# A change to a kernel

A Trainium2 kernel in raw Bass. Each change is traced through the code before it is run; then its result is given, and at the end why.

## The inputs

From the reference program:

~~~python
D_MODEL = 1024
BATCH = 1
SEQ = 1024
DEPTH = 2
DEC_BATCH = 8
DEC_SEQ = 8
PAST_LEN = 1024
PAGE_SIZE = 128
HEAD_DIM = 64
NSA_HEADS = 8
NSA_KV_HEADS = 2
NSA_GROUP = NSA_HEADS // NSA_KV_HEADS
NSA_WIDTH = NSA_HEADS * HEAD_DIM
KV_WIDTH = NSA_KV_HEADS * HEAD_DIM
NSA_COLS = NSA_WIDTH + 6 * KV_WIDTH + 3 * NSA_HEADS
RWKV_HEADS = 8
RWKV_WIDTH = RWKV_HEADS * HEAD_DIM
MIX_WIDTH = NSA_WIDTH + RWKV_WIDTH
DECAY_LORA = 64
ICLR_LORA = 64
GATE_LORA = 128
RW_COLS = 3 * RWKV_WIDTH + DECAY_LORA + ICLR_LORA + GATE_LORA
RW_SPLITS = (RWKV_WIDTH, RWKV_WIDTH + DECAY_LORA, 2 * RWKV_WIDTH + DECAY_LORA,
             3 * RWKV_WIDTH + DECAY_LORA, 3 * RWKV_WIDTH + DECAY_LORA + ICLR_LORA)
IN_COLS = NSA_COLS + RW_COLS
CMP_BLOCK = 32
CMP_STRIDE = 16
CMP_HIDDEN = 256
SEL_BLOCK = 64
SEL_TOPK = 8
N_LOCAL_BLOCKS = 2
WINDOW = 256
QUERY_BLOCK = 128
D_FF = 2752
CONV_WIDTH = 3
ROPE_THETA = 10000.0
NORM_EPS = 1e-6
GN_EPS = 64e-5
NEG_BIG = -1e30
~~~

The reference program's inputs, by name, type and shape:

~~~text
x_prompt: float32 [1, 1024, 1024]
x_sample: float32 [8, 8, 1024]
cache_kv: float32 [2, 80, 128, 4, 2, 64]
page_table: int32 [8, 8]
state_win: float32 [2, 8, 256, 2, 2, 64]
state_wkv: float32 [2, 8, 8, 64, 64]
state_shift: float32 [2, 8, 1792]
state_conv: float32 [2, 8, 2, 2752]
norm_mix: float32 [2, 1024]
w_in: float32 [2, 1024, 3096]
cmp_pe: float32 [2, 2, 32, 64]
cmp_w1: float32 [2, 2, 2048, 256]
cmp_w2: float32 [2, 2, 256, 64]
rw_mu: float32 [2, 1792]
rw_w0: float32 [2, 512]
rw_w_b: float32 [2, 64, 512]
rw_a0: float32 [2, 512]
rw_a_b: float32 [2, 64, 512]
rw_g_b: float32 [2, 128, 512]
rw_k_k: float32 [2, 512]
rw_k_a: float32 [2, 512]
rw_r_k: float32 [2, 8, 64]
rw_gn_w: float32 [2, 512]
rw_gn_b: float32 [2, 512]
w_out: float32 [2, 1024, 1024]
norm_ffn: float32 [2, 1024]
ffn_w_gate: float32 [2, 1024, 2752]
ffn_w_up: float32 [2, 1024, 2752]
ffn_conv_w: float32 [2, 3, 2752]
ffn_conv_b: float32 [2, 2752]
ffn_w_down: float32 [2, 2752, 1024]
norm_final: float32 [1024]
~~~

## The kernel

This version passes the check below. Parts that the changes do not touch are left out, as marked.

~~~python
from contextlib import ExitStack, contextmanager
import itertools
import math
import numpy as np
import concourse.bass as bass
from concourse import mybir
F32 = mybir.dt.float32
F32R = mybir.dt.float32r
I32 = mybir.dt.int32
ALU = mybir.AluOpType
ACT = mybir.ActivationFunctionType
AX = mybir.AxisListType
# ... lines 13 to 31 left out
CH = 64
# ... lines 33 to 36 left out
BANK = 512
E05 = math.exp(-0.5)
_W = [("ident", P), ("ones", P), ("blk", P), ("gmask", P), ("gmask_s", P), ("lev", 6 * CH),
      ("restart", NT), ("cvalid", 8 * 64), ("cadd", 8 * 64), ("keep", 8 * 16), ("add", 8 * 16),
      ("causal", P), ("band", 384), ("low16", 256), ("low17", 289), ("swin", 264), ("snew", 8),
      ("skeep", 17), ("sadd", 17), ("hsel", 8), ("same", 64), ("seqt", NB * CH), ("seqp", NB), ("ident2", CH)]
# ... lines 43 to 47 left out
def constants():
# ... lines 49 to 54 left out
    put("ident", np.eye(P))
# ... lines 56 to 72 left out
    put("ident2", (p % 64)[:, None] == a[None, :])
# ... lines 74 to 120 left out
    for n, after in zip(nums, nums[1:] + [None]):
# ... lines 122 to 153 left out
def mid(ap, n):
    return ap.unsqueeze(1).to_broadcast([ap.shape[0], n, ap.shape[1]])
# ... lines 156 to 172 left out
def projections(nc, ps, cst, cbuf, ptab, carried, l, first, first_in, qT, ksT, kwT, vs, vw, gate, wend, kcz, vcz, A, O, X):
# ... lines 174 to 179 left out
    with Scope(nc) as sc, stage(nc, names) as (
# ... lines 181 to 356 left out
        def _(pool):
            def split_piece(j):
# ... lines 359 to 363 left out
                elif i == nf or i == nf + 1:
# ... lines 365 to 398 left out
        def nsa_tensor(pe):
            def turn(d):
# ... lines 401 to 408 left out
                for i in range(1 if n < 3 else 2):
                    mm = pe.transpose(ps[:, b + i * P:b + i * P + m], kvt[0:m, d % 3, i * P:(i + 1) * P], cst["ident"][0:m, 0:m])
# ... lines 411 to 452 left out
        def _(pe):
# ... lines 454 to 473 left out
            for b, (o, w) in zip(sum_banks, GROUPS):
                pe.matmul(ps[:, b * BANK:b * BANK + w], cst["ones"], rs[:, o:o + w], start=True, stop=True)
            for t in range(TT):
                w = tokens(t)
                m = pe.matmul(ps[0:w, 6 * BANK + 400 + t:6 * BANK + 401 + t], rs[:, t * P:t * P + w], cst["ones"][:, 0:1], start=True, stop=True)
# ... lines 479 to 608 left out
        def nsa_vector(dve):
            for s in range(NSA_STEPS):
                if s < len(NSA_GROUPS) * TT:
# ... lines 612 to 615 left out
                    x1, x2 = x[:, :, 0, :], x[:, :, 1, :]
# ... lines 617 to 620 left out
                    dve.tensor_tensor(ta, x1, cos, ALU.mult)
                    dve.tensor_tensor(tc, x2, sin, ALU.mult)
                    dve.tensor_tensor(td, x2, cos, ALU.mult)
                    dve.tensor_tensor(te, x1, sin, ALU.mult).then_inc(ta_done, 1)
                    dve.wait_ge(ta_done, s + 1)
                    dve.tensor_tensor(x1, ta, tc, ALU.subtract).then_inc(rotated, 1)
# ... lines 627 to 685 left out
        def _(dve):
            dve.memset(rs9[:, :], 1.0).then_inc(rs9_scaled, 1)
            dve.memset(pick[:, :], 0.0).then_inc(picked, 1)
            if l == 0:
                dve.wait_ge(g_in, 16)
                for k in range(KD):
# ... lines 692 to 696 left out
                    elif k > 1:
# ... lines 698 to 711 left out
            dve.tensor_copy(pick[:, 6:8], cst["blk"][:, 63:65]).then_inc(picked, 1)
# ... lines 713 to 718 left out
            for i, f in enumerate(F_ORDER):
# ... lines 720 to 748 left out
                if 3 <= i < 7:
                    for at in (0, 32, 64):
                        hp = i - 3
                        m = dve.tensor_copy(wide[hp][at:at + 8, :].rearrange("p (h c) -> p h c", c=HD), bc(cst["ident"][at:at + 8, at + 2 * hp:at + 2 * hp + 2], HD))
# ... lines 753 to 760 left out
    done = 0
    for i in range(1, SCAN_STEPS + 1):
        if i <= LEAD:
            next(chunk)
        next(scan)
        while done * (SCAN_STEPS - LEAD) < SAMPLE_STEPS * (i - LEAD):
            next(sample)
            done += 1
    assert next(scan, "end") == "end" and next(sample, "end") == "end" and next(chunk, "end") == "end"
def scan_with_samples(nc, ps, cst, l, first, first_in, early, early_in, rows_early_in, scan_kept, wend, kcz, vcz, qT, gate, ptab, A, O, X):
    HALF = (slice(0, 64), slice(64, 128))
# ... lines 772 to 801 stand in the diff
        base = nc.sbuf_base
        region = sc.sb("sc_region", [P, 13600])
        kvp2, kvc, kt, ksT, wT = sc.place(base, (("sa_kvp", [P, 2, 4, 1024]), ("sa_kvc", [P, 4, 4, P]), ("sa_kt", [P, 4, 8, 64]), ("sa_ksT", [P, 2, 512]), ("sa_wT", [P, 272])))
        (_, _, eG, eAT, eCT, eXX, eys, ep1, ebkr, eUV, eGV, eyo, eAM, eS8, emasks) = sc.place(base, (
            ("sc_arbk_at", [P, 4, 4, CH]), ("sc_vT_at", [P, 4, CH]), ("sc_G", [P, 2, 4, P]), ("sc_AT", [P, 4, CH]), ("sc_CT", [P, LEVELS, 4, CH]),
            ("sc_XX", [P, 2, 4, CH]), ("sc_ys", [P, 4, CH]), ("sc_p1", [P, 4, 64]), ("sc_bkr", [P, 4, P]), ("sc_UV", [P, 2, 4, 64]), ("sc_GV", [P, 2, 4, 64]),
            ("sc_yo", [P, 4, 64]), ("sc_AM", [P, 2, 4, NB, CH]), ("sc_S8", [P, 4, NB, 64]), ("sc_masks", [P, sum(w for _, w in parts)])))
        earbk, evT = first
        eUVm = eAM[:, :, :, :, :].rearrange("p a h n t -> p (a h n t)").rearrange("p (n e h d) -> p n e h d", n=NB, e=2, h=4)
        eoff, o = {}, 0
        for name, w in parts:
# ... lines 813 to 822 left out
        CT = sc.sb("rc_CT", [P, 2, 2, 4, CH])
        XX = sc.sb("rc_XX", [P, 2, 2, 4, CH])
# ... lines 825 to 830 left out
        S = sc.sb("rc_S", [P, 2, 4, 64])
        masks = sc.sb("rc_masks", [P, P + 6 * CH + CH])
        gmask, lev, ident2 = masks[:, 0:P], masks[:, P:P + 6 * CH], masks[:, P + 6 * CH:P + 7 * CH]
# ... lines 834 to 863 left out
        BA, BB, BC, BD = (b * BANK for b in range(4, 8))
        def load_pair(sp, p):
            u = p % 2
            for s in range(2):
                c = 2 * p + s
                sp.dma_start(arbk[:, u, s], arbk_d[c].rearrange("p h (a t) -> p h a t", a=4)).then_inc(rows_in[u], 16)
                sp.dma_start(vT[:, u, s], xmT[8:12, :, c * CH:(c + 1) * CH].rearrange("h p t -> p h t")).then_inc(rows_in[u], 16)
# ... lines 871 to 882 left out
        def chunk_sync(sp):
            sp.wait_ge(e_rows_copied, 1)
# ... lines 885 to 890 left out
            for e in range(2):
                sp.dma_start(yr_d[SEQ:NT, 256 * e:256 * e + 256], eyo[HALF[e]].rearrange("p h d -> p (h d)")).then_inc(e_kept, 16)
# ... lines 893 to 899 left out
        def chunk_tensor(pe):
            pe.wait_ge(first_in, 32 * (l + 1))
            for h in range(4):
                for e in range(2):
                    bk = earbk[HALF[e], h, 2:4, :].rearrange("p a t -> p (a t)")
                    ar = earbk[HALF[e], h, 0:2, :].rearrange("p a t -> p (a t)")
                    m = pe.matmul(ps[:, BA + e * BANK + h * P:BA + e * BANK + (h + 1) * P], bk, ar, start=True, stop=True)
            m.then_inc(e_gram, 1)
            for h in range(4):
                pe.transpose(ps[:, BC + h * P:BC + (h + 1) * P], earbk[:, h, 2:4, :].rearrange("p a t -> p (a t)"), cst["ident"])
            for h in range(4):
                for e in range(2):
                    o = BD + e * 256 + h * 64
# ... lines 913 to 923 stand in the diff
                    for which in range(2):
                        o = BB + which * 256 + h * 64
                        m = pe.matmul(ps[HALF[e], o:o + 64], eG[OTHER[e], e, h, 64 * which:64 * which + 64], eUV[OTHER[e], e, h, :], start=True, stop=True)
            m.then_inc(e_gv_done, 1)
            yield
            pe.wait_ge(e_state_in, 16)
            pe.wait_ge(e_am_ready, 1)
            for h in range(4):
                for e in range(2):
                    for n in range(NB):
                        m = pe.matmul(ps[HALF[e], BC + h * 64:BC + (h + 1) * 64], eAM[HALF[e], 0, h, n, :], eS8[HALF[e], h, n, :], start=(n == 0), stop=(n == NB - 1))
            m.then_inc(e_p1_done, 1)
            yield
            for n in range(1, LEVELS):
                pe.wait_ge(e_ct_ready, n + 1)
                pe.wait_ge(e_x_done, n)
                for h in range(4):
                    for e in range(2):
                        m = pe.matmul(ps[HALF[e], BA + h * 64:BA + (h + 1) * 64], eCT[HALF[e], n, h, :], eXX[HALF[e], 0, h, :], start=True, stop=True)
                m.then_inc(e_y_done, 1)
                yield
                pe.wait_ge(e_y_copied, n)
                if n == 1:
                    pe.wait_ge(e_x_made, 1)
# ... lines 948 to 955 stand in the diff
            pe.wait_ge(e_p1_copied, 1)
            pe.wait_ge(e_x_done, LEVELS)
            for h in range(4):
                for e in range(2):
                    m = pe.matmul(ps[HALF[e], BC + 256 + h * 64:BC + 320 + h * 64], eXX[HALF[e], 1, h, :], ep1[HALF[e], h, :], start=True, stop=True)
            m.then_inc(e_u_done, 1)
            yield
            pe.wait_ge(e_rm_ready, 1)
            pe.wait_ge(e_gv_copied, 1)
            pe.wait_ge(e_u_copied, 1)
            for h in range(4):
                for e in range(2):
                    o = ps[HALF[e], BB + h * 64:BB + (h + 1) * 64]
                    for n in range(NB):
                        pe.matmul(o, eAM[HALF[e], 1, h, n, :], eS8[HALF[e], h, n, :], start=(n == 0), stop=False)
                    m = pe.matmul(o, eG[HALF[e], e, h, 64:128], eUV[HALF[e], e, h, :], start=False, stop=True)
# ... lines 972 to 974 left out
            for h, b in enumerate((BA, BD, BC, BB)):
                if h == 3:
                    pe.wait_ge(e_out_copied, 1)
                for e in range(2):
                    m = pe.matmul(ps[HALF[e], b:b + BANK], ebkr[:, h, 64 * e:64 * e + 64], eUVm[:, :, e, h, :], start=True, stop=True)
                m.then_inc(e_st_done, 1)
            yield
        def chunk_scalar(act):
            act.wait_ge(e_rows, 1)
            for e in range(2):
                o = BD + e * 256
                act.copy(eUV[OTHER[e], e], ps[OTHER[e], o:o + 256].rearrange("p (h t) -> p h t", h=4))
            act.copy(ebkr[:, :, :], ps[:, BC:BC + BANK].rearrange("p (h t) -> p h t", h=4)).then_inc(e_rows_copied, 1)
            yield
            act.wait_ge(e_gv_done, 1)
            act.copy(eGV[:, :], ps[:, BB:BB + BANK].rearrange("p (w h t) -> p w h t", w=2, h=4)).then_inc(e_gv_copied, 1)
# ... lines 991 to 997 stand in the diff
                yield
                yield
            act.wait_ge(e_u_done, 1)
            for e in range(2):
                m = act.copy(eUV[HALF[e], e], ps[HALF[e], BC + 256:BC + BANK].rearrange("p (h t) -> p h t", h=4))
            m.then_inc(e_u_copied, 1)
            yield
            yield
            yield
        def chunk_pool(pool):
            pool.wait_ge(first_in, 32 * (l + 1))
            pool.wait_ge(e_masks_in, 32)
            seq = seqt.rearrange("p (b t) -> p b t", b=NB)
            for which, done in ((0, e_am_ready), (1, e_rm_ready)):
                for h in range(4):
                    m = pool.tensor_tensor(eAM[:, which, h], mid(earbk[:, h, which, :], NB), seq, ALU.mult)
# ... lines 1014 to 1023 left out
        def chunk_vector(dve):
            dve.memset(S[:, 0], 0.0).then_inc(zeroed, 1)
            dve.wait_ge(e_gmask_in, 16)
            dve.wait_ge(e_gram, 1)
            for e in range(2):
                dve.tensor_tensor(eG[:, e], ps[:, BA + e * BANK:BA + (e + 1) * BANK].rearrange("p (h t) -> p h t", h=4), mid(egmask, 4), ALU.mult).then_inc(e_masked, 1)
            dve.wait_ge(e_masked, 2)
            for e in range(2):
                m = dve.tensor_copy(eAT[HALF[e]], eG[HALF[e], e, :, 0:64])
            m.then_inc(e_at_ready, 1)
            dve.wait_ge(e_at_ready, 1)
            dve.wait_ge(masks_in, 48)
            for n in range(LEVELS):
                dve.tensor_tensor(eCT[:, n], eAT[:, :, :], mid(lev[:, n * CH:(n + 1) * CH], 4), ALU.mult).then_inc(e_ct_ready, 1)
# ... lines 1038 to 1045 stand in the diff
            dve.tensor_tensor(ep1[:, :, :], eGV[:, 0], ps[:, BC:BC + 256].rearrange("p (h t) -> p h t", h=4), ALU.add).then_inc(e_p1_copied, 1)
# ... lines 1047 to 1059 stand in the diff
            weigh(dve, 0, 14)
            dve.wait_ge(e_out_done, 1)
            dve.tensor_tensor(eyo[:, :, :], eGV[:, 1], ps[:, BB:BB + 256].rearrange("p (h t) -> p h t", h=4), ALU.add).then_inc(e_out_copied, 1)
            for n in (1, 2, 3, 5, 6, 7):
                m = dve.tensor_scalar(eUVm[:, n].rearrange("p e h d -> p (e h d)"), eUV[:, :].rearrange("p e h d -> p (e h d)"), seqp[:, n:n + 1], None, ALU.mult)
            m.then_inc(e_uvm_ready, 1)
            yield
            for h, b in enumerate((BA, BD, BC, BB)):
                dve.wait_ge(e_st_done, h + 1)
                dve.tensor_tensor(eS8[:, h], eS8[:, h], ps[:, b:b + BANK].rearrange("p (b t) -> p b t", b=NB), ALU.add).then_inc(e_s_added, 1)
                dve.wait_ge(e_s_added, h + 1)
                dve.tensor_tensor(eS8[:, h], eS8[:, h], bc(wend[:, h, NCH:NCH + NB], 64), ALU.mult).then_inc(e_s_ready, 1)
            yield
        def scan_sync(sp):
            for p in range(PAIRS):
                yield
                for s in range(2):
                    if s:
                        yield
                    sp.wait_ge(rows_copied, 2 * p + s + 1)
# ... lines 1080 to 1089 left out
                for s in range(2):
# ... lines 1091 to 1093 left out
                    for e in range(2):
                        sp.dma_start(yr_d[(2 * p + s) * CH:(2 * p + s + 1) * CH, 256 * e:256 * e + 256],
                                     yo[HALF[e], s].rearrange("p h d -> p (h d)")).then_inc(y_kept if p + 1 < PAIRS else scan_kept, 16)
                    yield
        def scan_tensor(pe):
            pe.wait_ge(zeroed, 1)
            for p in range(PAIRS):
                u = p % 2
                for s in range(2):
                    ab, tb, vb = 2 * s * BANK, (2 - 2 * s) * BANK, (3 - 2 * s) * BANK
                    if s == 0:
                        pe.wait_ge(rows_in[u], 64 * (p // 2 + 1))
# ... lines 1106 to 1109 left out
                    else:
                        pe.wait_ge(rows_copied, 2 * p + 1)
                    for h in range(4):
                        for e in range(2):
                            bk = arbk[HALF[e], u, s, h, 2:4, :].rearrange("p a t -> p (a t)")
                            ar = arbk[HALF[e], u, s, h, 0:2, :].rearrange("p a t -> p (a t)")
                            o = ab + e * BANK + h * P
                            m = pe.matmul(ps[:, o:o + P], bk, ar, start=True, stop=True)
                    m.then_inc(gram, 1)
                    if s:
                        pe.wait_ge(masked, 4 * p + 2)
                    elif p:
                        pe.wait_ge(s_ready, 2 * p)
                        pe.wait_ge(out_copied, 2 * p)
                    for h in range(4):
                        pe.transpose(ps[:, tb + h * P:tb + (h + 1) * P], arbk[:, u, s, h, 2:4, :].rearrange("p a t -> p (a t)"), cst["ident"])
                    for h in range(4):
                        for e in range(2):
                            o = vb + e * 256 + h * 64
                            m = pe.matmul(ps[OTHER[e], o:o + 64], vT[:, u, s, h, :], cst["ident"][:, 64 * e:64 * e + 64], start=True, stop=True)
                    m.then_inc(turned, 1)
                    yield
# ... lines 1132 to 1143 stand in the diff
                                o = (2 * s + 1) * BANK + which * 256 + h * 64
                                m = pe.matmul(ps[HALF[e], o:o + 64], G[OTHER[e], s, e, h, 64 * which:64 * which + 64], UV[OTHER[e], s, e, h, :], start=True, stop=True)
                    m.then_inc(gv_done, 1)
                yield
                for n in range(1, 6):
                    for s in range(2):
                        pe.wait_ge(ct_ready[s], 6 * p + n + 1)
                        pe.wait_ge(x_done[s], 6 * p + n)
                        for h in range(4):
                            for e in range(2):
                                o = 2 * s * BANK + h * 64
                                m = pe.matmul(ps[HALF[e], o:o + 64], CT[HALF[e], n % 2, s, h, :], XX[HALF[e], s, 0, h, :], start=True, stop=True)
                        m.then_inc(y_done[s], 1)
                    yield
                    for s in range(2):
                        pe.wait_ge(y_copied[s], 5 * p + n)
                        if n == 1:
                            pe.wait_ge(x1_made[s], p + 1)
                            pe.wait_ge(gv_copied, 2 * p + s + 1)
                        for h in range(4):
# ... lines 1164 to 1171 stand in the diff
                for s in range(2):
                    if p or s:
                        pe.wait_ge(s_ready, 2 * p + s)
                    for h in range(4):
                        for e in range(2):
                            m = pe.matmul(ps[HALF[e], h * 64:(h + 1) * 64], arbk[HALF[e], u, s, h, 0, :], S[HALF[e], s, h, :], start=True, stop=True)
                    m.then_inc(p1_done, 1)
                    yield
                    pe.wait_ge(p1_copied, 2 * p + s + 1)
                    pe.wait_ge(x_done[s], 6 * p + 6)
                    for h in range(4):
                        for e in range(2):
                            m = pe.matmul(ps[HALF[e], BANK + h * 64:BANK + (h + 1) * 64], XX[HALF[e], s, 1, h, :], p1[HALF[e], h, :], start=True, stop=True)
# ... lines 1185 to 1188 left out
                    for h in range(4):
                        for e in range(2):
                            m = pe.matmul(ps[HALF[e], 2 * BANK + h * 64:2 * BANK + (h + 1) * 64], bkr[:, s, h, 64 * e:64 * e + 64], UV[:, s, e, h, :], start=True, stop=True)
# ... lines 1192 to 1194 left out
                    else:
                        pe.wait_ge(x_done[1], 6 * p + 6)
                    for h in range(4):
                        for e in range(2):
                            o = ps[HALF[e], 3 * BANK + h * 64:3 * BANK + (h + 1) * 64]
                            pe.matmul(o, arbk[HALF[e], u, s, h, 1, :], S[HALF[e], s, h, :], start=True, stop=False)
                            m = pe.matmul(o, G[HALF[e], s, e, h, 64:128], UV[HALF[e], s, e, h, :], start=False, stop=True)
                    m.then_inc(out_done, 1)
                    yield
        def scan_scalar(act):
            for p in range(PAIRS):
                for s in range(2):
                    tb, vb = (2 - 2 * s) * BANK, (3 - 2 * s) * BANK
                    act.wait_ge(turned, 2 * p + s + 1)
# ... lines 1209 to 1211 left out
                    for e in range(2):
                        o = vb + e * 256
                        act.copy(UV[OTHER[e], s, e], ps[OTHER[e], o:o + 256].rearrange("p (h t) -> p h t", h=4))
                    act.copy(bkr[:, s, :, :], ps[:, tb:tb + BANK].rearrange("p (h t) -> p h t", h=4)).then_inc(rows_copied, 1)
                    yield
                for s in range(2):
                    o = (2 * s + 1) * BANK
                    act.wait_ge(gv_done, 2 * p + s + 1)
                    if p:
                        act.wait_ge(out_copied, 2 * p - 1 + s)
                    act.copy(GV[:, s], ps[:, o:o + BANK].rearrange("p (w h t) -> p w h t", w=2, h=4)).then_inc(gv_copied, 1)
# ... lines 1223 to 1229 stand in the diff
                    yield
                    yield
                for s in range(2):
                    yield
                    act.wait_ge(u_done, 2 * p + s + 1)
                    act.copy(UV[HALF[0], s, 0], ps[HALF[0], BANK:BANK + 256].rearrange("p (h t) -> p h t", h=4)).then_inc(u_top, 1)
                    yield
                    yield
# ... lines 1238 to 1245 stand in the diff
            for p in range(PAIRS):
                for s in range(2):
                    pool.wait_ge(at_ready, 2 * p + s + 1)
                    level(p, 0, s)
                    pool.wait_ge(ct_ready[s], 6 * p + 1)
                    if p:
                        pool.wait_ge(u_done, 2 * p - 1 + s)
                    pool.tensor_tensor(XX[:, s, 1], CT[:, 0, s], mid(ident2, 4), ALU.add).then_inc(x1_made[s], 1)
                    yield
                for s in range(2):
                    level(p, 1, s)
# ... lines 1257 to 1266 left out
        def scan_vector(dve):
            for p in range(PAIRS):
                for s in range(2):
                    dve.wait_ge(gram, 2 * p + s + 1)
                    for e in range(2):
                        o = (2 * s + e) * BANK
                        dve.tensor_tensor(G[:, s, e], ps[:, o:o + BANK].rearrange("p (h t) -> p h t", h=4), mid(gmask, 4), ALU.mult).then_inc(masked, 1)
                    dve.wait_ge(masked, 4 * p + 2 * s + 2)
                    if p:
                        dve.wait_ge(ct_ready[s], 6 * p)
                    for e in range(2):
                        m = dve.tensor_copy(AT[HALF[e], s], G[HALF[e], s, e, :, 0:64])
# ... lines 1279 to 1299 stand in the diff
                    dve.wait_ge(p1_done, done)
                    dve.wait_ge(gv_copied, done)
                    dve.tensor_tensor(p1[:, :, :], GV[:, s, 0], ps[:, 0:256].rearrange("p (h t) -> p h t", h=4), ALU.add).then_inc(p1_copied, 1)
                    yield
                    dve.wait_ge(u_done, done)
                    dve.tensor_copy(UV[HALF[1], s, 1], ps[HALF[1], BANK:BANK + 256].rearrange("p (h t) -> p h t", h=4)).then_inc(u_bottom, 1)
                    yield
                    dve.wait_ge(st_done, done)
                    dve.tensor_tensor(S[:, 1 - s], S[:, s], ps[:, 2 * BANK:2 * BANK + 256].rearrange("p (h t) -> p h t", h=4), ALU.add).then_inc(s_added, 1)
                    dve.wait_ge(s_added, done)
                    dve.tensor_tensor(S[:, 1 - s], S[:, 1 - s], wend[:, :, 2 * p + s:2 * p + s + 1].to_broadcast([P, 4, 64]), ALU.mult).then_inc(s_ready, 1)
# ... lines 1311 to 1340 left out
        def sample_tensor(pe):
# ... lines 1342 to 1344 left out
            for c in range(NB + 1):
                u = c % 2
                kvp, wk, kn, wn = kvp2[:, u], wk2[:, u], kn2[:, u], wn2[:, u]
                for i in range(2):
# ... lines 1349 to 1352 left out
                    elif c:
# ... lines 1354 to 1356 left out
                    for kg in (2 * i, 2 * i + 1):
                        for n in range(4):
                            o = (4 + kg) * BANK + n * P
                            m = pe.transpose(ps[:, o:o + P], kvc[:, n, kg, :], cst["ident"])
                    m.then_inc(k_turned, 1)
                    yield
                for kv in range(2):
                    for half in range(2):
                        b = (4 + 2 * kv + half) * BANK
                        for part in range(2):
# ... lines 1367 to 1374 left out
                            if c == 0 and kv == 0 and half == 0 and part == 0:
                                pe.wait_ge(weighed, 32)
                                for n in range(4):
                                    m = pe.matmul(ps[:, BD + n:BD + n + 1], wsum[:, n * P:(n + 1) * P], cst["ones"][:, 0:1], start=True, stop=True)
# ... lines 1379 to 1381 left out
                if c < NB:
                    pe.wait_ge(row_in[u], ROWS_IN * (c // 2 + 1))
                    for e in range(2):
                        pe.wait_ge(hid_ready, 4 * c + e + 1)
                        for n in range(4):
                            o = (4 + e) * BANK + n * P
                            m = pe.transpose(ps[:, o:o + P], kvp[:, n, e * 512 + 256:e * 512 + 384], cst["ident"])
                        m.then_inc(sel_turned, 1)
                    pe.wait_ge(hid_ready, 4 * c + 3)
                    for n in range(2):
                        pe.transpose(ps[:, BC + n * P:BC + (n + 1) * P], wk[:, n, 0:P], cst["ident"])
                    pe.transpose(ps[:, BC + 256:BC + 264], wn[:, 0:P], cst["ident"][0:8, 0:8])
                    pe.transpose(ps[:, BC + 264:BC + 272], kn[:, 0:P], cst["ident"][0:8, 0:8]).then_inc(win_turned, 1)
                pe.wait_ge(hid_ready, 4 * c + 4)
                for g in range(2):
                    for half in range(2):
                        pe.matmul(ps[64 * g:64 * g + 64, BD:BD + 64], w2[:, 0, half, :], hid[:, 0, half, g, :], start=(half == 0), stop=(half == 1))
                for g in range(2):
                    vo = ps[0:64, BD + 64 + g * 64:BD + 128 + g * 64] if c < NB else ps[64 * g:64 * g + 64, BD + 64:BD + 128]
# ... lines 1401 to 1411 left out
                for g in range(2):
                    m = pe.matmul(ps[32 * g:32 * g + 32, BD + 256:BD + 320], queries(g), kc[64 * g:64 * g + 64, :], start=True, stop=True)
# ... lines 1414 to 1426 left out
                pe.matmul(ps[0:64, BD + 384:BD + 401], K["same"], im[:, :], start=True, stop=True).then_inc(imp_done, 1)
                pe.wait_ge(w_exp, c + 1)
                pe.transpose(ps[0:64, BC + 320:BC + 384], pg[:, 1:65], cst["ident"][0:64, 0:64])
                for n in range(2):
                    pe.transpose(ps[:, BC + n * 64:BC + n * 64 + 64], sw[:, n * P:(n + 1) * P], cst["ident"][0:64, 0:64])
                pe.transpose(ps[0:8, BC + 128:BC + 192], sw[:, 256:264], cst["ident"][0:64, 0:64]).then_inc(p_turned, 1)
# ... lines 1433 to 1435 left out
                for g in range(2):
                    m = pe.matmul(ps[32 * g:32 * g + 32, BD + 448:BD + 512], pcT[0:63, 32 * g:32 * g + 32], vc[0:63, g, :], start=True, stop=True)
# ... lines 1438 to 1449 left out
                for n in range(8):
                    pe.transpose(ps[:, BA + n * 64:BA + n * 64 + 64], s_[:, n * P:(n + 1) * P], cst["ident"][0:64, 0:64])
                pe.transpose(ps[0:8, BB:BB + 64], s_[:, 1024:1032], cst["ident"][0:64, 0:64]).then_inc(s_turned, 1)
                yield
                pe.wait_ge(s_copied, c + 1)
                oo = [ps[32 * g:32 * g + 32, BD:BD + 64] for g in range(2)]
# ... lines 1456 to 1463 left out
        def sample_scalar(act):
            for n in range(4):
                yield
            for c in range(NB + 1):
# ... lines 1468 to 1503 left out
                act.activation(pg[:, 1:64], ps[0:64, BD + 256:BD + 319], ACT.Exp, bias=st[:, 1:2], scale=SCALE, accum_out=st[:, 2:3]).then_inc(c_exp, 1)
# ... lines 1505 to 1522 left out
                act.copy(pT[:, 0:8, :], ps[:, BA:BA + 512].rearrange("p (n t) -> p n t", n=8))
# ... lines 1524 to 1535 left out
        def sample_vector(dve):
# ... lines 1537 to 1550 left out
            step(dve.tensor_tensor(gv, gv, mid(K["hsel"], 3 * NB), ALU.mult))
            step(dve.tensor_reduce(gsel[:, :, :].rearrange("p b c -> p (b c)"), gv, AX.X, ALU.add))
            yield
            for c in range(NB + 1):
# ... lines 1555 to 1566 left out
                for n in range(6):
                    if c == 0 and n == 1:
                        dve.wait_ge(bias_done, 1)
                        dve.tensor_copy(bias[:, :], ps[:, BD:BD + 4]).then_inc(bias_kept, 1)
                    yield
                dve.wait_ge(c_made, c + 1)
                if c == NB:
                    for g in range(2):
                        hf = slice(64 * g, 64 * g + 64)
                        dve.tensor_copy(kcz[hf, hf], ps[hf, BD:BD + 64])
                        dve.tensor_copy(vcz[hf, hf], ps[hf, BD + 64:BD + 128]).then_inc(kc_kept, 1)
                    yield
                    return
                dve.tensor_copy(kc[:, :], ps[:, BD:BD + 64])
                dve.tensor_copy(vc[:, :, :], ps[0:64, BD + 64:BD + 192].rearrange("p (g d) -> p g d", g=2)).then_inc(kc_kept, 1)
                yield
                dve.wait_ge(c_scored, c + 1)
                step(dve.tensor_reduce(st[:, 0:1], ps[0:64, BD + 256:BD + 319], AX.X, ALU.max))
# ... lines 1585 to 1602 left out
                dve.tensor_tensor(im2[:, 0, :], ps[0:64, BD + 384:BD + 401], K["skeep"], ALU.mult).then_inc(imp_read, 1)
# ... lines 1604 to 1633 left out
                step(dve.tensor_scalar(o, ps[0:64, BD + 448:BD + 512], gsel[:, c, 0:1], None, ALU.mult))
                step(dve.scalar_tensor_tensor(out=o, in0=ps[0:64, BC + 256:BC + 320], scalar=st[:, 7:8], in1=o, op0=ALU.mult, op1=ALU.add))
                dve.scalar_tensor_tensor(out=o, in0=ps[0:64, BD:BD + 64], scalar=st[:, 14:15], in1=o, op0=ALU.mult, op1=ALU.add).then_inc(out_ready, 1)
# ... lines 1637 to 1663 left out
        def _(sp):
            o = 0
            for name, w in parts:
                a = CO[name][0]
                if name == "gmask_s":
                    sp.dma_start(emasks[:, o:o + w], const_d[:, a:a + w]).then_inc(e_gmask_in, 16)
                o += w
            o = 0
            for name in ("gmask", "lev", "ident2"):
                a, w = CO[name]
                sp.dma_start(masks[:, o:o + w], const_d[:, a:a + w]).then_inc(masks_in, 16)
# ... lines 1675 to 1677 left out
            for name, w in parts:
                a = CO[name][0]
                if name != "gmask_s":
                    sp.dma_start(emasks[:, o:o + w], const_d[:, a:a + w]).then_inc(e_masks_in, 16)
                o += w
            sp.dma_start(eS8[:, :, :, :], A["wkv_in"][l]).then_inc(e_state_in, 16)
# ... lines 1684 to 1759 left out
def load_weights(sp, ring, l, j, A):
# ... lines 1761 to 1767 left out
    elif kind == "gate":
        w = A["w_gate"][l, n]
    elif kind == "up":
# ... lines 1771 to 1811 left out
def prompt_mixing(nc, ps, cst, l, early, early_in, rows_early_in, scan_kept, home, ring, mixT, kcz, vcz, qT, ksT, kwT, vs, vw, gate, A, X):
    NI = len(ITEMS)
    attention_names = "scored masked maxed exped scaled normed turned copied valued summed chain_a"
# ... lines 1815 to 1817 left out
    with Scope(nc) as sc, stage(nc, f"{attention_names} {compressed_names} {output_names}") as (block, *sems):
        na, ncm = len(attention_names.split()), len(compressed_names.split())
        (scored, masked, maxed, exped, scaled, normed, turned, copied, valued, summed, chain_a) = sems[:na]
# ... lines 1821 to 1866 left out
        def attention_tensor(pe):
            def scores(i):
# ... lines 1869 to 1871 left out
                if 2 * i - 1 > 0:
                    pe.wait_ge(masked, 2 * i - 1)
# ... lines 1874 to 1879 left out
                if diagonal:
                    if i < 10:
                        pe.wait_ge(early_in, early_count)
                    for g in range(2):
                        b = score_bank(i, g) + w - P
                        pe.matmul(ps[:, b:b + P], cst["ident"], K["causal"], start=False, stop=True).then_inc(scored, 1)
            def transposes(i):
                n = ITEMS[i][4]
                for g in range(2):
# ... lines 1889 to 1892 left out
                    for a in range(n):
                        m = pe.transpose(ps[:, b + a * P:b + (a + 1) * P], s[:, i % LAG, g, a * P:(a + 1) * P], cst["ident"])
                    m.then_inc(turned, 1)
# ... lines 1896 to 1918 left out
        def attention_scalar(act):
# ... lines 1920 to 1928 left out
            for i in range(-LAG, NI + 2):
# ... lines 1930 to 1936 left out
                if 0 <= i < NI:
                    w = ITEMS[i][4] * P
                    for g in range(2):
                        act.wait_ge(turned, 2 * i + g + 1)
# ... lines 1941 to 1944 left out
        def attention_vector(dve):
            step = Chain(dve, chain_a)
            def mask(i):
# ... lines 1948 to 1951 left out
                elif i < 8:
                    dve.wait_ge(early_in, early_count)
                for g in range(2):
                    b = score_bank(i, g)
                    dve.wait_ge(scored, 2 * i + g + 1)
                    if i >= LAG:
                        dve.wait_ge(turned, 2 * (i - LAG) + g + 1)
                    x, top = s[:, i % LAG, g, 0:w], mx[:, job % 6, c, g:g + 1]
                    if br:
                        dve.tensor_tensor_reduce(out=x, in0=ps[:, b:b + w], in1=K["band"][:, 384 - w:384], scale=1.0, scalar=-3e38,
                                                 op0=ALU.add, op1=ALU.max, accum_out=top).then_inc(masked, 1)
                    else:
                        dve.tensor_tensor_reduce(out=x.rearrange("p (s d) -> p s d", d=64), in0=ps[:, b:b + w].rearrange("p (s d) -> p s d", d=64),
                                                 in1=bc(selm[:, t, g, 2 * a:2 * (a + n)], 64), scale=1.0, scalar=-3e38,
                                                 op0=ALU.add, op1=ALU.max, accum_out=top).then_inc(masked, 1)
                if last:
                    dve.wait_ge(masked, 2 * i + 2)
# ... lines 1969 to 2002 left out
        def compressed_tensor(pe):
            for k, t in enumerate(T_ORDER):
# ... lines 2005 to 2012 left out
                for r in range(R4):
                    m = pe.transpose(ps[:, CB + r * P:CB + (r + 1) * P], cg[:, r * P:(r + 1) * P], cst["ident"])
# ... lines 2015 to 2030 left out
        def compressed_vector(dve):
            step = Chain(dve, chain_c)
            dve.memset(pgb[:, :, :], 0.0).then_inc(padded, 1)
            for k, t in enumerate(T_ORDER):
# ... lines 2035 to 2041 left out
                step(dve.tensor_tensor(heads(cs), heads(ps[:, CB:CB + BANK]), mid(K["cadd"][:, t * 64:(t + 1) * 64], HH), ALU.add))
# ... lines 2043 to 2056 left out
                step(dve.tensor_tensor(im[:, :, :], im[:, :, :], mid(K["keep"][:, t * 16:(t + 1) * 16], 2), ALU.mult))
                step(dve.tensor_tensor(im[:, :, :], im[:, :, :], mid(K["add"][:, t * 16:(t + 1) * 16], 2), ALU.add))
                yield
                for g in range(2):
                    dve.tensor_tensor(eq[:, g], mid(im[:, g, :], 16), bc(im[:, g, :], 16), ALU.is_equal).then_inc(compared, 1)
                for g in range(2):
                    dve.tensor_tensor(gt[:, g], mid(im[:, g, :], 16), bc(im[:, g, :], 16), ALU.is_gt).then_inc(compared, 1)
# ... lines 2064 to 2105 left out
        def output_tensor(pe):
# ... lines 2107 to 2116 left out
            for j in range(TT):
# ... lines 2118 to 2128 left out
                for hp in range(4):
                    m = pe.transpose(ps[:, OB + hp * P:OB + hp * P + n], o[0:n, hp * P:(hp + 1) * P], cst["ident"][0:n, 0:n])
# ... lines 2131 to 2134 left out
            for r in range(R4):
                m = pe.transpose(ps[:, OB + r * NS:OB + (r + 1) * NS], os_[:, r * P:(r + 1) * P], cst["ident"][0:NS, 0:NS])
# ... lines 2137 to 2279 left out
def dense_layer(nc, ps, cst, l, ring, mixT, mixl, home, carried, A, O, X):
# ... lines 2281 to 2287 left out
    with Scope(nc) as sc, stage(
            nc, "x_in0 x_in1 stored0 stored1 g_in conv_in sent w_hi w_ready products taken mix_hi mix_split added x_hi x_split squared acc_done summed sums_read "
                "rooted rs_ready gate_scaled edges conv0 conv1 conv_done silu_done weighed h_done h_hi h_split zeroed normed spread copied", ring.w_in) as (
            block, x_in0, x_in1, stored0, stored1, g_in, conv_in, sent, w_hi, w_ready, products, taken, mix_hi, mix_split, added, x_hi, x_split, squared, acc_done, summed, sums_read,
            rooted, rs_ready, gate_scaled, edges, conv0, conv1, conv_done, silu_done, weighed, h_done, h_hi, h_split, zeroed, normed, spread, copied):
# ... lines 2293 to 2301 left out
        before = sc.sb("de_before", [P, FF, NB, 2])
# ... lines 2303 to 2369 left out
        def _(pe):
            def sums():
                for i, (o, w) in enumerate(GROUPS):
                    b = (5 + i) * BANK
                    m = pe.matmul(ps[:, b:b + w], cst["ones"], rs[:, o:o + w], start=True, stop=True)
# ... lines 2375 to 2401 left out
            if last:
                pe.wait_ge(acc_done, 2 * (KD - 1))
                for t in range(TT):
                    w = min(P, NT - t * P)
                    m = pe.matmul(ps[0:w, 7 * BANK + 400 + t:7 * BANK + 401 + t], rs[:, t * P:t * P + w], cst["ones"][:, 0:1], start=True, stop=True)
                m.then_inc(summed, 1)
                pe.wait_ge(rs_ready, 2)
                for t in range(TT):
                    w = min(P, NT - t * P)
                    o = (5 + t // 3) * BANK + t % 3 * P
                    m = pe.matmul(ps[:, o:o + w], r9[0:w, t:t + 1].to_broadcast([w, P]), cst["ident"][0:w, 0:w], start=True, stop=True)
                m.then_inc(spread, 1)
        @block.scalar
        def _(act):
# ... lines 2416 to 2418 left out
            for j, (kind, n, f0, kt) in enumerate(jobs):
# ... lines 2420 to 2428 left out
                elif kind == "down" and f0 == closing:
# ... lines 2430 to 2438 left out
                    if last and n == KD - 2:
                        act.wait_ge(zeroed, 2)
# ... lines 2441 to 2447 left out
                elif kind in ("up", "both"):
# ... lines 2449 to 2456 left out
        def _(dve):
            def square(n, done, x, gain):
# ... lines 2459 to 2465 left out
                elif n > 1:
# ... lines 2467 to 2478 left out
            dve.memset(ge[:, 0:2], 0.0).then_inc(zeroed, 1)
            dve.memset(r9[:, :], 1.0).then_inc(zeroed, 1)
# ... lines 2481 to 2485 left out
            dve.wait_ge(zeroed, 1)
            for j, (kind, n, f0, kt) in enumerate(jobs):
                bank = 3 * (j % 2)
                if kind in ("out", "down"):
# ... lines 2490 to 2504 left out
                    elif shut:
# ... lines 2506 to 2581 left out
def trunk(nc, A, O, X):
    with ExitStack() as top:
        pst = top.enter_context(nc.psum_tensor("ps", [P, 8 * BANK], F32))
        ps = pst[:, :]
        cbuf = top.enter_context(nc.sbuf_tensor("cbuf", [P, 3 * P], F32))
        ptab = top.enter_context(nc.sbuf_tensor("ptab", [1, NB * PAGES], I32))
        cst = {n: cbuf[:, i * P:(i + 1) * P] for i, n in enumerate(("ident", "ones", "blk"))}
        early_in, rows_early_in, scan_kept, first_in = (top.enter_context(nc.semaphore(n)) for n in ("early_in", "rows_early_in", "scan_kept", "first_in"))
        for l in range(L):
            with Scope(nc) as mixed:
# ... lines 2592 to 2603 left out
                projections(nc, ps, cst, cbuf, ptab, carried, l, first, first_in, qT, ksT, kwT, vs, vw, gate, wend, kcz, vcz, A, O, X)
                scan_with_samples(nc, ps, cst, l, first, first_in, early, early_in, rows_early_in, scan_kept, wend, kcz, vcz, qT, gate, ptab, A, O, X)
# ... lines 2606 to 2608 left out
                prompt_mixing(nc, ps, cst, l, early, early_in, rows_early_in, scan_kept, home, ring, mixT, kcz, vcz, qT, ksT, kwT, vs, vw, gate, A, X)
            with tail:
                dense_layer(nc, ps, cst, l, ring, mixT, mixl, home, carried, A, O, X)
# ... lines 2612 to 2693 left out
~~~

## The check

Each version is built for the chip and then run in the instruction-level simulator with its race detector on. The run must end, and the outputs must be finite and agree with the reference within bounds. A version can fail by a data race, a semaphore race, a deadlock, NaN or inf, wrong values, a read of memory that it has not written, or a refusal by the build. The simulator fills memory that was never written with NaN and refuses most reads of bytes that still belong to an earlier tile. The race detector takes semaphore waits and drains, with what follows from them, as order. Queue order serves between TensorE's matmuls and transposes, except in the row-tile case below; on another engine it does not order a compute instruction's write after an earlier compute instruction's read, whatever the distance. It also counts as data races, when nothing orders them, two engines on one PSUM bank and 32-partition quadrant, reads included; two matmuls from different row tiles of one tiling mode into one bank and quadrant; and two Pool instructions in which different Q7 cores both read or both write the same 16 partitions, the cores being counted from each operand's start partition. A wait on an engine's compute instruction covers its earlier compute instructions. Most reads of SBUF or PSUM bytes last written under another tensor's name are refused, padding included.

## Change 1, to the kernel above

~~~diff
--- before.py
+++ after.py
@@ -772,30 +772,30 @@
     OTHER = (slice(64, 128), slice(0, 64))
     arbk_d, xmT, yr_d, vr_d = X["arbk"], X["xmT"], X["yr"], X["vr"]
     cache, kvrows, winr, state_win, os_d, const_d = A["cache"], O["kvrows"], X["winr"], A["state_win"], X["os"], A["const"]
-    scan_names = ("rows_in0 rows_in1 masks_in zeroed gram turned masked at_ready ct_ready0 ct_ready1 x1_made0 x1_made1 rows_copied "
+    scan_names = ("rows_in0 rows_in1 masks_in zeroed gram turned masked at_ready ct_ready0 ct_ready1 x1_made0 x1_made1 x1_added0 x1_added1 rows_copied "
                   "gv_done gv_copied y_done0 y_done1 y_copied0 y_copied1 z_done0 z_done1 x_done0 x_done1 p1_done p1_copied u_done "
                   "u_top u_bottom st_done s_added s_ready out_done out_copied rows_kept y_kept")
     sample_names = ("row_in0 row_in1 sorted q_sorted cm_in gates_in prepared weighed bias_done bias_kept k_turned k_even k_odd hidden hid_ready sel_turned "
                     "win_turned c_made kc_kept ks_kept kw_kept c_scored w_scored s_scored c_maxed c_exp c_ready imp_ready w_masked "
                     "w_exp imp_done imp_read p_turned p_copied c_out w_out s_masked s_exp s_turned s_copied s_out "
                     "out_ready o_kept chain_s w1_in gs_kept copied_out")
-    chunk_names = ("e_state_in e_gmask_in e_masks_in e_gram e_masked e_rows e_rows_copied e_x_made e_ct_ready e_y_done e_y_copied e_z_done e_x_done "
+    chunk_names = ("e_state_in e_gmask_in e_masks_in e_gram e_masked e_rows e_rows_copied e_x_made e_x_added e_ct_ready e_y_done e_y_copied e_z_done e_x_done "
                    "e_am_ready e_rm_ready e_p1_done e_p1_copied e_u_done e_u_copied e_uvm_ready e_st_done e_out_done e_out_copied e_gv_done "
                    "e_gv_copied e_s_added e_s_ready e_at_ready e_kept e_through")
     LEVELS = 3
     with Scope(nc) as sc, stage(nc, f"{scan_names} {sample_names} {chunk_names}") as (block, *sems):
         scan_sems, sample_sems = sems[:len(scan_names.split())], sems[len(scan_names.split()):len(sems) - len(chunk_names.split())]
-        (e_state_in, e_gmask_in, e_masks_in, e_gram, e_masked, e_rows, e_rows_copied, e_x_made, e_ct_ready, e_y_done, e_y_copied, e_z_done, e_x_done,
+        (e_state_in, e_gmask_in, e_masks_in, e_gram, e_masked, e_rows, e_rows_copied, e_x_made, e_x_added, e_ct_ready, e_y_done, e_y_copied, e_z_done, e_x_done,
          e_am_ready, e_rm_ready, e_p1_done, e_p1_copied, e_u_done, e_u_copied, e_uvm_ready, e_st_done, e_out_done, e_out_copied, e_gv_done,
          e_gv_copied, e_s_added, e_s_ready, e_at_ready, e_kept, e_through) = sems[len(sems) - len(chunk_names.split()):]
-        (rows_in0, rows_in1, masks_in, zeroed, gram, turned, masked, at_ready, ct0, ct1, x1m0, x1m1, rows_copied,
+        (rows_in0, rows_in1, masks_in, zeroed, gram, turned, masked, at_ready, ct0, ct1, x1m0, x1m1, x1a0, x1a1, rows_copied,
          gv_done, gv_copied, yd0, yd1, yc0, yc1, zd0, zd1, xd0, xd1, p1_done, p1_copied, u_done,
          u_top, u_bottom, st_done, s_added, s_ready, out_done, out_copied, rows_kept, y_kept) = scan_sems
         (row_in0, row_in1, sorted_, q_sorted, cm_in, gates_in, prepared, weighed, bias_done, bias_kept, k_turned, k_even, k_odd, hidden, hid_ready, sel_turned,
          win_turned, c_made, kc_kept, ks_kept, kw_kept, c_scored, w_scored, s_scored, c_maxed, c_exp, c_ready, imp_ready, w_masked,
          w_exp, imp_done, imp_read, p_turned, p_copied, c_out, w_out, s_masked, s_exp, s_turned, s_copied, s_out,
          out_ready, o_kept, chain_sem, w1_in, gs_kept, copied_out) = sample_sems
-        rows_in, ct_ready, x1_made = (rows_in0, rows_in1), (ct0, ct1), (x1m0, x1m1)
+        rows_in, ct_ready, x1_made, x1_added = (rows_in0, rows_in1), (ct0, ct1), (x1m0, x1m1), (x1a0, x1a1)
         y_done, y_copied, z_done, x_done = (yd0, yd1), (yc0, yc1), (zd0, zd1), (xd0, xd1)
         row_in = (row_in0, row_in1)
         parts = (("gmask_s", P), ("seqt", NB * CH), ("seqp", NB))
@@ -913,11 +913,6 @@
                     m = pe.matmul(ps[OTHER[e], o:o + 64], evT[:, h, :], cst["ident"][:, 64 * e:64 * e + 64], start=True, stop=True)
             m.then_inc(e_rows, 1)
             yield
-            pe.wait_ge(e_ct_ready, 1)
-            for h in range(4):
-                for e in range(2):
-                    m = pe.matmul(ps[HALF[e], BA + h * 64:BA + (h + 1) * 64], eCT[HALF[e], 0, h, :], cst["ident"][HALF[e], 64 * e:64 * e + 64], start=True, stop=True)
-            m.then_inc(e_y_done, 1)
             pe.wait_ge(e_rows_copied, 1)
             for h in range(4):
                 for e in range(2):
@@ -948,8 +943,6 @@
                 for h in range(4):
                     for e in range(2):
                         y, xt = eys[HALF[e], h, :], eXX[HALF[e], 1, h, :]
-                        if n < LEVELS - 1:
-                            pe.matmul(ps[HALF[e], BD + h * 64:BD + (h + 1) * 64], xt, y, start=True, stop=True)
                         m = pe.matmul(ps[HALF[e], BD + 256 + h * 64:BD + 320 + h * 64], y, xt, start=True, stop=True)
                 m.then_inc(e_z_done, 1)
                 yield
@@ -991,7 +984,7 @@
             yield
             yield
             for n in range(1, LEVELS):
-                act.wait_ge(e_y_done, n + 1)
+                act.wait_ge(e_y_done, n)
                 if n > 1:
                     act.wait_ge(e_z_done, n - 1)
                 act.copy(eys[:, :, :], ps[:, BA:BA + 256].rearrange("p (h t) -> p h t", h=4)).then_inc(e_y_copied, 1)
@@ -1038,8 +1031,8 @@
             dve.wait_ge(e_ct_ready, 1)
             dve.tensor_tensor(eXX[:, 1], eCT[:, 0], mid(ident2, 4), ALU.add).then_inc(e_x_made, 1)
             yield
-            dve.wait_ge(e_y_done, 1)
-            dve.tensor_tensor(eXX[:, 0], ps[:, BA:BA + 256].rearrange("p (h t) -> p h t", h=4), mid(ident2, 4), ALU.add).then_inc(e_x_done, 1)
+            dve.wait_ge(e_x_made, 1)
+            dve.transpose(eXX[:, 0].rearrange("p h t -> p (h t)"), eXX[:, 1].rearrange("p h t -> p (h t)")).then_inc(e_x_done, 1)
             yield
             dve.wait_ge(e_p1_done, 1)
             dve.wait_ge(e_gv_copied, 1)
@@ -1047,13 +1040,15 @@
             yield
             for n in range(1, LEVELS):
                 yield
-                j = 0 if n < LEVELS - 1 else 1
-                x = eXX[:, j:].rearrange("p j h t -> p (j h t)")
+                x0, x1 = (eXX[:, j].rearrange("p h t -> p (h t)") for j in range(2))
                 dve.wait_ge(e_z_done, n)
                 dve.wait_ge(e_x_done, n)
-                if n == 1:
-                    dve.wait_ge(e_x_made, 1)
-                dve.tensor_tensor(x, x, ps[:, BD + 256 * j:BD + BANK], ALU.add).then_inc(e_x_done, 1)
+                if n < LEVELS - 1:
+                    dve.tensor_tensor(x1, x1, ps[:, BD + 256:BD + BANK], ALU.add).then_inc(e_x_added, 1)
+                    dve.wait_ge(e_x_added, n)
+                    dve.transpose(x0, x1).then_inc(e_x_done, 1)
+                else:
+                    dve.tensor_tensor(x1, x1, ps[:, BD + 256:BD + BANK], ALU.add).then_inc(e_x_done, 1)
                 yield
             yield
             dve.wait_ge(w1_in, 96)
@@ -1132,12 +1127,6 @@
                 for s in range(2):
                     pe.wait_ge(rows_copied, 2 * p + 2)
                     pe.wait_ge(masked, 4 * p + 2 * s + 2)
-                    pe.wait_ge(ct_ready[s], 6 * p + 1)
-                    for h in range(4):
-                        for e in range(2):
-                            o = 2 * s * BANK + h * 64
-                            m = pe.matmul(ps[HALF[e], o:o + 64], CT[HALF[e], 0, s, h, :], cst["ident"][HALF[e], 64 * e:64 * e + 64], start=True, stop=True)
-                    m.then_inc(y_done[s], 1)
                     for h in range(4):
                         for e in range(2):
                             for which in range(2):
@@ -1164,8 +1153,6 @@
                             for e in range(2):
                                 o = (2 * s + 1) * BANK + h * 64
                                 y, xt = ys[HALF[e], s, h, :], XX[HALF[e], s, 1, h, :]
-                                if n < 5:
-                                    pe.matmul(ps[HALF[e], o:o + 64], xt, y, start=True, stop=True)
                                 m = pe.matmul(ps[HALF[e], o + 256:o + 320], y, xt, start=True, stop=True)
                         m.then_inc(z_done[s], 1)
                     yield
@@ -1223,7 +1210,7 @@
                 yield
                 for n in range(1, 6):
                     for s in range(2):
-                        act.wait_ge(y_done[s], 6 * p + n + 1)
+                        act.wait_ge(y_done[s], 5 * p + n)
                         if p or n > 1:
                             act.wait_ge(z_done[s], 5 * p + n - 1)
                         act.copy(ys[:, s], ps[:, 2 * s * BANK:2 * s * BANK + 256].rearrange("p (h t) -> p h t", h=4)).then_inc(y_copied[s], 1)
@@ -1238,8 +1225,12 @@
         def scan_pool(pool):
             pool.wait_ge(masks_in, 48)
             def level(p, n, s):
-                if p or n > 1:
-                    pool.wait_ge(y_done[s], 6 * p + n - 1)
+                if n == 0 and p:
+                    pool.wait_ge(y_done[s], 5 * p - 1)
+                elif n == 1 and p:
+                    pool.wait_ge(y_done[s], 5 * p)
+                elif n > 2:
+                    pool.wait_ge(y_done[s], 5 * p + n - 2)
                 if n == 2:
                     pool.wait_ge(x1_made[s], p + 1)
                 pool.tensor_tensor(CT[:, n % 2, s], AT[:, s], mid(lev[:, n * CH:(n + 1) * CH], 4), ALU.mult).then_inc(ct_ready[s], 1)
@@ -1279,21 +1270,22 @@
                     m.then_inc(at_ready, 1)
                     yield
                 for s in range(2):
-                    o = 2 * s * BANK
-                    dve.wait_ge(y_done[s], 6 * p + 1)
-                    dve.tensor_tensor(XX[:, s, 0], ps[:, o:o + 256].rearrange("p (h t) -> p h t", h=4), mid(ident2, 4), ALU.add).then_inc(x_done[s], 1)
+                    dve.wait_ge(x1_made[s], p + 1)
+                    dve.transpose(XX[:, s, 0].rearrange("p h t -> p (h t)"), XX[:, s, 1].rearrange("p h t -> p (h t)")).then_inc(x_done[s], 1)
                 yield
                 for n in range(1, 6):
                     yield
                     for s in range(2):
                         o = (2 * s + 1) * BANK
-                        j = 0 if n < 5 else 1
-                        x = XX[:, s, j:].rearrange("p j h t -> p (j h t)")
+                        x0, x1 = (XX[:, s, j].rearrange("p h t -> p (h t)") for j in range(2))
                         dve.wait_ge(z_done[s], 5 * p + n)
                         dve.wait_ge(x_done[s], 6 * p + n)
-                        if n == 1:
-                            dve.wait_ge(x1_made[s], p + 1)
-                        dve.tensor_tensor(x, x, ps[:, o + 256 * j:o + BANK], ALU.add).then_inc(x_done[s], 1)
+                        if n < 5:
+                            dve.tensor_tensor(x1, x1, ps[:, o + 256:o + BANK], ALU.add).then_inc(x1_added[s], 1)
+                            dve.wait_ge(x1_added[s], 4 * p + n)
+                            dve.transpose(x0, x1).then_inc(x_done[s], 1)
+                        else:
+                            dve.tensor_tensor(x1, x1, ps[:, o + 256:o + BANK], ALU.add).then_inc(x_done[s], 1)
                     yield
                 for s in range(2):
                     done = 2 * p + s + 1
~~~

### Trace

1. The diff, hunk by hunk.
 - Names: `x1_added0 x1_added1` and `e_x_added` are added to the name strings and, at the same positions, to the unpack tuples.
 - `chunk_tensor`, level 0: the block that waits `e_ct_ready` for 1, turns `eCT[.., 0]` into bank BA and increments `e_y_done` is removed.
 - `chunk_tensor`, levels: the z matmul into BD columns 0 to 255 is removed.
 - `chunk_scalar`: the wait on `e_y_done` goes from `n + 1` to `n`.
 - `chunk_vector`: `eXX[:, 0]` is now made by `dve.transpose` from `eXX[:, 1]`, at level 0 and at n=1.
 - `scan_tensor`: the level-0 turn and its `ct_ready` wait are removed, as is the left z matmul.
 - `scan_scalar`: `6 * p + n + 1` becomes `5 * p + n`.
 - `scan_pool`: the `level` waits on `y_done` are rewritten.
 - `scan_vector`: XX[0] is made by transposing XX[1].

2. Names. `x1_added0 x1_added1` follows `x1_made1` in the string, and `x1a0, x1a1` follows `x1m1` in the tuple. `e_x_added` follows `e_x_made` in both. The slices use the name counts, so the positions agree.

3. Does a Vector transpose give the right matrix? The Trainium skill's Vector engine page says it transposes 32×32 blocks independently, SBUF to SBUF, and does not move a block to another position. The operand is [128, 256], four heads of 64 columns, with halves at partitions 0-63 and 64-127. Both dims divide by 32. A 64×64 matrix comes out right if its off-diagonal 32-blocks are zero.
 - Scan: x0 is rebuilt at level 0 and for n=1..4. If level n joins blocks of 2^n into 2^(n+1), the widest block transposed is 32, at n=4. n=5 makes the 64-wide block and writes only x1.
 - Chunk: `LEVELS = 3`, so the transposed blocks are 2 and 4 wide.
 - The table `lev` is filled in left-out lines. Doubling fits six levels for CH=64 and three for the 8-token samples.
 - Algebra: the old x0 gained `xt.T @ y` while x1 gains `y.T @ xt`, which are transposes of each other. The old level 0 gave (CT+I) transposed. The values hold.

4. Scan counts. `y_done[s]` now counts 5 per pair.
 - p=0: `act` waits 1..5, and PE gives 1 at n=1. p=1, n=1: 6. These agree.
 - `level` slots. At p=1, n=0 overwrites CT slot 0, last read by the n=4 matmul of p=0, whose count is 4 = `5 * p - 1`. n=1 overwrites slot 1, last read at n=5, count 5 = `5 * p`. n=3 needs the n=1 read, 5p+1 = `5 * p + n - 2`. n=5 needs 5p+3, which it gets. n=2 overwrites slot 0, read only by the pool add, and it waits `x1_made`.
 - `x1_added[s]` gains four per pair. The wait `4 * p + n` asks 1..4 for p=0 and 5..8 for p=1, which matches.

5. Scan order. The first transpose writes XX[0] after `x1_made[s]` reaches p+1. The last PE reader of XX[0] in pair p-1 is y at n=5, ahead of the z whose `z_done` 5p the DVE has already waited on.
 - In the loop, `z_done[s]` for 5p+n covers the PE reads of both halves before either is rewritten. The transpose's read of x1 precedes the next add through `x_done[s]`.
 - The GV matmuls lost `ct_ready` but keep `pe.wait_ge(masked, 4 * p + 2 * s + 2)`, which covers `G` and bank 2s+1. At n=1, `ct_ready[s]` for 6p+2 and `masked` cover bank 2s. The pool's rewrite of XX[1] waits `u_done`, which follows `x_done[s]` 6p. Closed.

6. Chunk level order. `dve.wait_ge(e_x_made, 1)` precedes the first transpose. At n=1 the wait `e_z_done` 1 covers the PE reads, `e_x_added` 1 orders the add before the transpose, and `e_x_done` reaches 2. At n=2 the add brings it to 3, which is what `pe.wait_ge(e_x_done, LEVELS)` asks. `act` waits `e_y_done` for 1 and 2, and PE increments it at n=1 and n=2. No count is short.

7. The removed chunk block also took `pe.wait_ge(e_ct_ready, 1)`. What did that wait cover? On the DVE: `e_gmask_in`, `e_gram`, then two `tensor_tensor(eG[:, e], ps[:, BA + e * BANK:...], ...)` incrementing `e_masked`, then `eAT`, then the first `eCT` multiply incrementing `e_ct_ready`. So a value of 1 implied that both halves of `eG` were written and both banks BA and BB read.
 Next on PE now stands `pe.wait_ge(e_rows_copied, 1)`, then `pe.matmul(ps[HALF[e], o:o + 64], eG[OTHER[e], e, h, ...], eUV[...])` with `o = BB + which * 256 + h * 64`. This reads `eG` and writes bank BB, 5.

8. Does `e_rows_copied` bring the DVE in? Its increment is on `act.copy(ebkr...)`, and `act` in that segment waits only `e_rows` 1. That comes from PE's own vT matmuls, issued after the gram matmuls and the transposes. Nothing in that chain waits on `e_masked`, `e_at_ready` or `e_ct_ready`. The earlier PE waits of the chunk are only `first_in`.

9. Does the interleaving bring an order? After the chunk's first yield, `next(scan)` puts scan segment one on the PE queue: `zeroed` 1, `rows_in[0]` 64, gram, transposes, turn. `zeroed` is incremented by the DVE memset of `S`, ahead of the mask multiplies, so it does not cover them. `rows_in` comes from DMAs. The `masked` wait there is only for s=1, in a later segment. Four lines after the `rows_in` wait are left out; for p=0 nothing printed shows a DVE wait. The sample generator does not start within LEAD.

10. So two pairs between the DVE and PE stand without order. The DVE writes `eG` while PE reads `eG` for GV. The DVE reads BB for e=1 while PE writes BB on the same quadrants. The Trainium skill's PSUM page treats two engines on one bank and quadrant as a collision, with no arbitration by the hardware. The DVE may also be late for another cause: it first waits for the `gmask_s` DMA.

11. Weighing. The transpose values, counts and slots hold. The missing `e_masked` order in `chunk_tensor` is present on every schedule, in layer 0 already. If PE actually ran ahead, `eG` would hold stale or unwritten bytes, but that depends on timing; the unordered accesses do not. The forecast is a data race on `eG` and bank BB.

Verdict before the run: it fails with a data race (chance of passing: 7 in 100).

### Result

The version failed with a data race.

~~~text
RaceCondition: Single-core race (core 0)
READ(sc_G_41_4785) without proper synchronization with prior op WRITE(sc_G_41_4785) which is DVE instruction #587, but this READ is only synchronized with DVE instructions through #586.
Prior Instruction I-11386 : DVE TensorTensor wait:S[e_gram]>=1 out=[dt.float32@sc_G_41_4785_set:[[1024, 128], [1, 512]]] in=[dt.float32@ps_set+2048:[[4096, 128], [1, 512]], dt.float32@sc_masks_53_4797_set:[[648, 128], [0, 4], [1, 128]]] op=AluOpType.mult  update:S[e_masked]++1
Current Instruction I-5989 :  PE Matmult wait:S[e_rows_copied]>=1 out=[dt.float32@ps_set+2560:[[4096, 64], [1, 64]]] in=[dt.float32@sc_UV_48_4792_set+32768:[[512, 64], [1, 64]], dt.float32@sc_G_41_4785_set+65536:[[1024, 64], [1, 64]]] start_tensor_calc=True stop_tensor_calc=True tile_size=(64, 64) tile_position=(64, 0) 
~~~

## Trying a fix

Steps 7 to 10 found it. `ps_set+2560` is BB in I-5989, the first GV matmul; `ps_set+2048` is BA in I-11386, the `e = 0` mask multiply. The removed `e_ct_ready` wait ordered them. PE needs both `e_masked` increments before GV, covering `eG` and bank BB.

~~~diff
--- before.py
+++ after.py
@@ -914,4 +914,5 @@
             m.then_inc(e_rows, 1)
             yield
+            pe.wait_ge(e_masked, 2)
             pe.wait_ge(e_rows_copied, 1)
             for h in range(4):
~~~

Both mask multiplies increment `e_masked`, so a count of 2 places the `eG` writes and the reads of BA and BB before GV. The DVE reaches 2 earlier than the first `e_ct_ready` increment on which PE used to wait, so no new deadlock is expected. The scan keeps its own `masked` wait. What remains is a fault that this race hid, in the transposes, the rewritten pool slots or left-out lines; the traced counts make that unlikely. Chance of passing: 88 in 100.

The patched version passed the check.

The run confirms that the fault is gone and that the race hid no second one in the simulator; the patched version was not run on a chip. The patch cures the fault. It adds no more order than GV needs: PE waits for the two mask multiplies, and no longer for the `eAT` copies or the first `eCT` multiply. It keeps the whole change, and `scan_tensor` already waits on `masked` at the matching place.

## Why change 1 failed

The check's rule decides: between two engines only a semaphore wait or a drain, with what follows from it, is order. Before the change `pe.wait_ge(e_ct_ready, 1)` protected the GV matmuls, through the DVE's earlier instructions. On a chip the fault could do harm: the Trainium skill's overview calls unsynchronised access between engines a real hazard, and its PSUM page makes two engines on one bank and quadrant at the same time a hardware error.

The trace in hindsight. Steps 7 and 8 decided it: they listed what `e_ct_ready` had implied and showed that `e_rows_copied` leads back only to PE's own matmuls. Recounted, these hold: `y_done` 5 per pair, `x1_added` 4 per pair, `e_x_done` 3, and the CT slot waits `5 * p - 1`, `5 * p` and `5 * p + n - 2`.

Step 10's second pair, on bank BB, is not named by the message; the patched version closes it too, since `e_masked` at 2 covers the DVE's reads of BA and BB. Step 3 rested on the left-out `lev` table, and step 9 on four left-out lines after `rows_in`. The pass of the patched version settles the block transposes and the new counts for the simulator.

To carry over. When a wait is deleted, alone or with the block that it guarded, list everything it implied through the signalling engine's earlier instructions. Then check that each later access on that queue that conflicts with one of those instructions is still ordered after it, by another wait or a drain, directly or through what follows from them.
